# A change to a kernel

A Trainium2 kernel in raw Bass. Each change is traced through the code before it is run; then its result is given, and at the end why.

## The inputs

From the reference program:

~~~python
D_MODEL = 1024
BATCH = 1
SEQ = 1024
DEPTH = 1
HEAD_DIM = 64
SWA_Q_HEADS = 8
SWA_KV_HEADS = 2
SWA_GROUP = SWA_Q_HEADS // SWA_KV_HEADS
WINDOW = 128
BLOCK = 128
FOX_HEADS = 8
SWA_WIDTH = SWA_Q_HEADS * HEAD_DIM
SWA_KV_WIDTH = SWA_KV_HEADS * HEAD_DIM
FOX_WIDTH = FOX_HEADS * HEAD_DIM
NUM_BUCKETS = 32
MAX_DISTANCE = 128
PEER_HEADS = 8
N_KEYS = 128
N_EXPERTS = N_KEYS * N_KEYS
PEER_TOPK = 16
PEER_QDIM = 128
PEER_HALF = PEER_QDIM // 2
PEER_CHUNK = 128
N_MOD = 6
EPS = 1e-6
NEG = -1e30
IN_SPLITS = (SWA_WIDTH, SWA_KV_WIDTH, SWA_KV_WIDTH, FOX_WIDTH, FOX_WIDTH, FOX_WIDTH, FOX_HEADS, D_MODEL, D_MODEL)
IN_WIDTH = sum(IN_SPLITS)
IN_OFFSETS = tuple(int(o) for o in np.cumsum(IN_SPLITS)[:-1])
kernel_name = "gated_swa_fox_peer_hybrid"
_drawn_inputs = setup_inputs
def setup_inputs(seed: int = 0) -> dict:
    key = jax.random.key(seed)
    ks = jax.random.split(key, 20)
    f32 = jnp.float32
    nrm = lambda k, shape, s: jax.random.normal(k, shape, f32) * s
    return {
        "x": nrm(ks[0], (BATCH, SEQ, D_MODEL), 1.0),
        "c": nrm(ks[1], (BATCH, D_MODEL), 1.0),
        "norm_mix_g": 1.0 + nrm(ks[2], (DEPTH, D_MODEL), 0.02),
        "norm_ffn_g": 1.0 + nrm(ks[3], (DEPTH, D_MODEL), 0.02),
        "w_ada": nrm(ks[4], (DEPTH, D_MODEL, N_MOD * D_MODEL), 0.5 * D_MODEL ** -0.5),
        "b_ada": nrm(ks[5], (DEPTH, N_MOD * D_MODEL), 0.02),
        "w_in": nrm(ks[6], (DEPTH, D_MODEL, IN_WIDTH), D_MODEL ** -0.5),
        "b_forget": 2.0 + nrm(ks[7], (DEPTH, FOX_HEADS), 0.5),
        "sinks": nrm(ks[8], (DEPTH, SWA_Q_HEADS), 0.5),
        "w_branch_a": nrm(ks[9], (DEPTH, SWA_WIDTH, D_MODEL), SWA_WIDTH ** -0.5),
        "w_branch_b": nrm(ks[10], (DEPTH, FOX_WIDTH, D_MODEL), FOX_WIDTH ** -0.5),
        "w_out": nrm(ks[11], (DEPTH, D_MODEL, D_MODEL), D_MODEL ** -0.5),
        "rel_bias": nrm(ks[12], (NUM_BUCKETS, SWA_Q_HEADS), 0.5),
        "w_query": nrm(ks[13], (DEPTH, D_MODEL, PEER_HEADS * PEER_QDIM), D_MODEL ** -0.5),
        "sub_keys": nrm(ks[14], (DEPTH, PEER_HEADS, 2, N_KEYS, PEER_HALF), PEER_HALF ** -0.5),
        "expert_down": nrm(ks[15], (DEPTH, N_EXPERTS, D_MODEL), D_MODEL ** -0.5),
        "expert_up": nrm(ks[16], (DEPTH, N_EXPERTS, D_MODEL), 0.3),
        "final_norm_g": 1.0 + nrm(ks[17], (D_MODEL,), 0.02),
    }
def setup_inputs(seed=0):
    import zlib
    import numpy as np
    out = dict(_drawn_inputs(seed))
    spreads = {}
    factors = {'norm_mix_g': 8.0,
     'norm_ffn_g': 7.541,
     'b_ada': 4.055,
     'b_forget': 2.716,
     'sinks': 104.297,
     'rel_bias': 3.675,
     'final_norm_g': 22.616}
    for name, (base, spread) in spreads.items():
        noise = np.random.default_rng([zlib.crc32(name.encode()), seed]).standard_normal(out[name].shape)
        drawn = base * np.exp(spread * noise) if base else spread * noise
        out[name] = __import__('jax').numpy.asarray(drawn.astype(out[name].dtype))
    for name, factor in factors.items():
        out[name] = (out[name] * factor).astype(out[name].dtype)
    return out
~~~

## The kernel

This version passes the check below. Parts that the changes do not touch are left out, as marked.

~~~python
from contextlib import ExitStack
import numpy as np
import concourse.bass as bass
from concourse import mybir
F32 = mybir.dt.float32
F32R = mybir.dt.float32r
U32 = mybir.dt.uint32
BF16 = mybir.dt.bfloat16
ALU = mybir.AluOpType
ACT = mybir.ActivationFunctionType
AX = mybir.AxisListType
P = 128
D = 1024
KT = D // P
S = 1024
TT = S // P
# ... lines 17 to 22 left out
HD = 64
# ... lines 24 to 31 left out
PEER_HEADS = 8
TOPK = 16
# ... lines 34 to 41 left out
SCALE = HD ** -0.5
# ... lines 43 to 62 left out
        self.psum = ctx.enter_context(nc.psum_tensor("psum", [P, 8, HALF], F32))
        self.count = 0
    def at(self, name, shape, kb, dt=F32):
        return self.nc.alloc_sbuf_tensor_at(name, shape, dt, offset=SBUF_BASE + int(kb * 1024))
    def sem(self, name):
        return self.nc.alloc_semaphore(name)
# ... lines 69 to 77 left out
def dense_cols(h):
    return slice(h * HALF, min((h + 1) * HALF, SD))
# ... lines 80 to 108 left out
class NormEnd:
    UNITS = NH * KT
    FULL = 4
    GRP = TT // NH
    def __init__(self, nc, m, t, name, which, rows, scaled, banks, kb):
        self.nc, self.m, self.t, self.which = nc, m, t, which
        self.rows, self.scaled, self.banks = rows, scaled, banks
# ... lines 116 to 121 left out
    def turn(self, pe, u):
# ... lines 123 to 127 left out
        for i in range(self.GRP):
            mm = self.nc.tensor.transpose(self.m.psum[:, u % self.banks, i * P:(i + 1) * P],
                                          self.rows[:, self.GRP * g + i, k * P:(k + 1) * P], self.t.ident[:])
# ... lines 131 to 159 left out
def first_norm(nc, m, t, a):
# ... lines 161 to 170 left out
    rows = m.at("fn_rows", [9 * KT, P], 167)
# ... lines 172 to 180 left out
    columns = m.sem("fn_columns")
# ... lines 182 to 187 left out
    GRP = end.GRP
    with nc.Block() as block:
        @block.sync
        def _(sp):
# ... lines 192 to 199 left out
            for src, n in ((a.c, 1), (a.b_ada, 6), (a.norm_mix_g, 1), (a.norm_ffn_g, 1)):
                sp.dma_start(rows[at:at + n * KT, :], src[0].rearrange("(k p) -> k p", p=P)).then_inc(small, 16)
# ... lines 202 to 216 left out
        def _(act):
            act.wait_ge(cturned, 1)
            nc.scalar.activation(t.cols[:], m.psum[:, 6, 0:9 * KT], ACT.Copy).then_inc(columns, 1)
# ... lines 220 to 234 left out
        def _(dve):
            def scale(g):
                c = slice(GRP * g, GRP * g + GRP)
# ... lines 238 to 273 left out
        def _(pe):
            pe.wait_ge(small, 64)
            nc.tensor.transpose(m.psum[:, 6, 0:9 * KT], rows[:], t.ident[0:9 * KT, 0:9 * KT]).then_inc(cturned, 1)
# ... lines 277 to 290 left out
        mm = nc.tensor.matmul(out, l_lo(k), r_hi(k), start=False, stop=k == steps - 1)
    return mm
def projections(nc, m, t, a):
# ... lines 294 to 317 left out
    with nc.Block() as block:
# ... lines 319 to 338 left out
        def _(act):
            def split(g, u, n=P):
# ... lines 341 to 343 left out
                nc.scalar.activation(w_hi[:, u, :, 0:n], raw[:, u, :, 0:n], ACT.Copy).then_inc(hi, 1)
            def q_step(g, u):
                split(g + 1, 1 - u)
                act.wait_ge(done, g + 1)
                nc.scalar.activation(t.qkvT[:, g], m.psum[:, 2 * u:2 * u + 2], ACT.Copy).then_inc(out, 1)
# ... lines 349 to 391 left out
        def _(pool):
# ... lines 393 to 400 left out
            for n in range(MODS * KT):
# ... lines 402 to 407 left out
                for h in range(2):
                    cols = slice(h * PART, (h + 1) * PART)
# ... lines 410 to 453 left out
def values(nc, m, t, a):
    fl = m.at("v_forget", [FOX_HEADS, S], 188)
    fe = m.at("v_forget_exp", [FOX_HEADS, S], 192)
    one = m.at("v_ones", [FOX_HEADS, S], 196)
# ... lines 458 to 472 left out
    with nc.Block() as block:
        @block.sync
        def _(sp):
# ... lines 476 to 479 left out
            for g in range(2):
                for half in range(2):
                    sp.dma_start(t.kdup[half * HD:(half + 1) * HD, g], t.qkvT[g * HD:(g + 1) * HD, 4]) \
# ... lines 483 to 543 left out
def attention(nc, m, t):
# ... lines 545 to 586 left out
    before = [sum(len(g) for g in groups[:j]) for j in range(NJ + 1)]
# ... lines 588 to 614 left out
    with nc.Block() as block:
# ... lines 616 to 630 left out
        def _(pool):
            for par in range(2):
                nc.gpsimd.memset(q_st[(1 - par) * HD:(2 - par) * HD, :, par], 0.0).then_inc(q_zero, 1)
            pool.wait_ge(q_zero, 2)
            nc.gpsimd.tensor_copy(k_st[:, 0], t.qkvT[:, 10]).then_inc(k_fox, 1)
            def pair(i, last):
# ... lines 637 to 647 left out
            pairs(pool, pair)
        @block.tensor
        def _(pe):
            for sem in (scored, turned, weighted):
                pe.sem_inc(sem, 1)
            def score(i, j):
                br, par, n = JOBS[j]
                if isinstance(i, int) and i == 0 and j == 0:
                    pe.wait_ge(q_zero, 2)
                if j == 0:
                    pe.wait_ge(q_fox, i * 2 + 2)
                    pe.wait_ge(k_fox, i + 1)
                if j == FOX:
                    pe.wait_ge(q_win, i * 2 + 2)
                    pe.wait_ge(k_win, i + 1)
                after(pe, maxed, i * NJ + (j - 1))
                ks = keys(JOBS[j])
                k0, w = ks[0] * P, len(ks) * P
                for h in range(0, w, HALF):
                    x = min(HALF, w - h)
                    diag = h + x == w and br == 0
                    o = (2 * (j % 2)) * HALF + h
                    mm = nc.tensor.matmul(flat[:, o:o + x], q_st[:, br, par, n * P:(n + 1) * P],
                                          k_st[:, br, k0 + h:k0 + h + x], start=True, stop=not diag)
                    if diag:
                        mm = nc.tensor.matmul(flat[:, o + x - P:o + x], t.ident[:], t.mask[:],
                                              start=False, stop=True)
                mm.then_inc(scored, 1)
# ... lines 676 to 686 left out
            def weigh(i, j):
# ... lines 688 to 693 left out
                for y, kt in enumerate(ks):
                    col = i * P + (P + par * HD) if br == 0 else (i // 2) * HD
                    mm = nc.tensor.matmul(m.psum[:, 6 + j % 2, 0:HD], pT[:, j % 2, y * P:(y + 1) * P],
                                          t.v[:, kt, bass.ds(col, HD)], start=y == 0, stop=y == len(ks) - 1)
                mm.then_inc(weighted, 1)
            def pair(i, last):
                for j in range(NJ):
                    run(i, last, j, (score, AHEAD_S), (turn, 1), (weigh, 0))
            for j in range(AHEAD_S):
                score(0, j)
            turn(0, 0)
            pairs(pe, pair)
        @block.scalar
        def _(act):
# ... lines 708 to 717 left out
            def copy(i, j):
                copies(act, lambda o, x: nc.scalar.activation(o, x, ACT.Copy), 0, copied_a, i, j)
            def stage(br, c, sem):
                for par in range(2):
                    rows = slice(par * HD, (par + 1) * HD)
                    if not isinstance(c, int):
                        hold(act, t)
                    nc.scalar.activation(q_st[rows, br, par], t.qkvT[rows, c], ACT.Copy, scale=SCALE) \
                        .then_inc(sem, 1)
            def pair(i, last):
# ... lines 728 to 739 left out
            pairs(act, pair)
        @block.vector
        def _(dve):
# ... lines 743 to 782 left out
            def divide(i, j):
# ... lines 784 to 786 left out
                nc.vector.tensor_scalar(t.o[:, 1 - br, n, bass.ds(i * P + par * HD, HD)],
                                        m.psum[:, 6 + j % 2, 0:HD], rc[:, j:j + 1], None, ALU.mult) \
                    .then_inc(normed, 1)
            def pair(i, last):
# ... lines 791 to 797 left out
            pairs(dve, pair)
def mixing(nc, m, t, a):
# ... lines 800 to 821 left out
    with nc.Block() as block:
# ... lines 823 to 840 left out
        def _(pe):
# ... lines 842 to 850 left out
            def chunk(g, u):
# ... lines 852 to 854 left out
                for br in range(2):
                    for h in range(NH):
                        cols = slice(h * HALF, (h + 1) * HALF)
# ... lines 858 to 864 left out
        def _(act):
            for x in range(UNITS):
                c, h = divmod(x, NH)
                act.wait_ge(turned, x + 1)
                nc.scalar.activation(oT_hi[:, c, h * HALF:(h + 1) * HALF], m.psum[:, x % 8], ACT.Copy) \
                    .then_inc(o_hi, 1)
            def split(g, u):
# ... lines 872 to 874 left out
                nc.scalar.activation(w_hi[:, u], raw[:, u], ACT.Copy).then_inc(hi, 1)
            def step(g, u, last=False):
# ... lines 877 to 880 left out
                nc.scalar.activation(t.mixT_hi[:, g], mix[:, u], ACT.Copy).then_inc(m_hi, 1)
# ... lines 882 to 890 left out
        def _(dve):
            for x in range(UNITS):
                c, h = divmod(x, NH)
                cols = slice(h * HALF, (h + 1) * HALF)
# ... lines 895 to 928 left out
def out_and_norm(nc, m, t, a):
    SLOTS = 4
    GRP = TT // NH
# ... lines 932 to 955 left out
    with nc.Block() as block:
        @block.sync
        def _(sp):
            for k in range(KT):
# ... lines 960 to 962 left out
                if k >= KT - NH:
                    h = k - (KT - NH)
                    rows = slice(h * GRP * P, (h + 1) * GRP * P)
                    sp.dma_start(x[:, h * GRP:(h + 1) * GRP], a.x[0, rows, :].rearrange("(i p) n -> p i n", p=P)) \
                        .then_inc(x_landed[h], 16)
            for i in range(TT):
                sp.wait_ge(added, 2 * i + 2)
                sp.dma_start(t.x1[i * P:(i + 1) * P, :], x[:, i]).then_inc(stored[i], 16)
# ... lines 971 to 973 left out
        def _(act):
            for k in range(KT):
                act.wait_ge(w_landed[k % SLOTS], 16 * (k // SLOTS + 1))
                nc.scalar.activation(w_hi[:, k], raw[:, k % SLOTS], ACT.Copy).then_inc(hi, 1)
# ... lines 978 to 997 left out
        def _(pe):
            def product(b, i, h, k):
                rows = slice(i * P, (i + 1) * P)
                cols = slice(h * HALF, (h + 1) * HALF)
                out = m.psum[:, b]
                nc.tensor.matmul(out, t.mixT_hi[:, k, rows], w_hi[:, k, cols], start=k == 0, stop=False)
                nc.tensor.matmul(out, t.mixT_hi[:, k, rows], w_lo[:, k, cols], start=False, stop=False)
                return nc.tensor.matmul(out, t.mixT_lo[:, k, rows], w_hi[:, k, cols], start=False,
# ... lines 1006 to 1021 left out
        def _(dve):
            def scale(g):
                c = slice(GRP * g, GRP * g + GRP)
# ... lines 1025 to 1034 left out
            for g in range(NH * TT):
                i, h = divmod(g, NH)
                cols = slice(h * HALF, (h + 1) * HALF)
# ... lines 1038 to 1057 left out
        body(first + count - unroll + u, u)
def at_least(eng, sem, value):
    if not (isinstance(value, int) and value <= 0):
        eng.wait_ge(sem, value)
class Ahead:
    def __init__(self, nc, m, t, a, name, first, count):
        self.nc, self.m, self.t, self.a = nc, m, t, a
        self.first, self.count = first, count
        self.raw = m.at(name + "downT", [P, 2, KT, P], 172)
        self.hi = m.at(name + "downT_hi", [P, 2, KT, P], 180, F32R)
        self.lo = [m.at(name + "downT_lo0", [P, KT, P], 188, F32R), m.at(name + "downT_lo1", [P, KT, P], 15, F32R)]
        self.out = m.at(name + "gelu", [P, 2, SD], 7)
        self.landed = [m.sem(f"{name}downT_landed{i}") for i in range(2)]
        self.hi_done = m.sem(name + "downT_hi_done")
        self.lo_done = m.sem(name + "downT_lo_done")
        self.gelued = m.sem(name + "gelu_done")
        self.stored = [m.sem(f"{name}gelu_stored{i}") for i in range(2)]
    def load(self, sp, n, u):
        at_least(sp, self.lo_done, n - 1)
        e = n + self.first
        src = self.a.expert_downT[e] if isinstance(e, int) else \
            self.a.expert_downT[bass.ds(e, 1)].rearrange("o p k n -> (o p) k n")
        sp.dma_start(self.raw[:, u], src).then_inc(self.landed[u], 16)
    def store(self, sp, n, u):
        sp.wait_ge(self.gelued, n * 2 + 2)
        e = n + self.first
        dst = self.t.gelus[e] if isinstance(e, int) else self.t.gelus[bass.ds(e, 1), :, :].rearrange("o p c -> (o p) c")
        sp.dma_start(dst, self.out[:, u]).then_inc(self.stored[u], 16)
    def split(self, act, n, u):
        act.wait_ge(self.landed[u], (n - u) * 8 + 16)
        at_least(act, self.gelued, n * 2 - 2)
        self.nc.scalar.activation(self.hi[:, u], self.raw[:, u], ACT.Copy).then_inc(self.hi_done, 1)
    def rest(self, pool, n, u):
        pool.wait_ge(self.hi_done, n + 1)
        self.nc.gpsimd.tensor_tensor(self.lo[u][:], self.raw[:, u], self.hi[:, u].bitcast(F32), ALU.subtract) \
            .then_inc(self.lo_done, 1)
    def product(self, out, u, h, k):
        cols = dense_cols(h)
        out = quarters(out[:, 0:cols.stop - cols.start])
        mm = self.nc.tensor.matmul
        mm(out, self.hi[:, u, k], dense_of(self.t.hT_hi, k, h), start=k == 0, stop=False)
        mm(out, self.hi[:, u, k], dense_of(self.t.hT_lo, k, h), start=False, stop=False)
        return mm(out, self.lo[u][:, k], dense_of(self.t.hT_hi, k, h), start=False, stop=k == KT - 1)
    def gelu(self, act, psum, n, u, h):
        if h == 0:
            at_least(act, self.stored[u], (n - u) * 8)
        cols = dense_cols(h)
        self.nc.scalar.activation(self.out[:, u, cols], psum[:, 0:cols.stop - cols.start], ACT.Gelu) \
            .then_inc(self.gelued, 1)
    def finish(self, sp):
        for u in range(2):
            sp.wait_ge(self.stored[u], 16 * (self.count // 2))
AHEAD_HEADS = 2 * PEER_HEADS
AHEAD_ROUTING = AHEAD_HEADS + 4
AHEAD_TABLE = 48
AHEAD = AHEAD_ROUTING + AHEAD_TABLE
FRESH = N_CHUNKS - AHEAD
def routing(nc, m, t, a):
    HT = TT // 2
    ah = Ahead(nc, m, t, a, "ra_", 0, AHEAD_ROUTING)
    raw = m.at("r_raw", [P, 2, KT, P], 84)
    w_hi = m.at("r_hi", [P, 2, KT, P], 92, F32R)
    w_lo = m.at("r_lo", [P, 2, KT, P], 100, F32R)
    qT = m.at("r_qT", [P, 2, S], 108)
    knat = m.at("r_keys", [P, 2 * PEER_HEADS, HD], 116)
    kT = m.at("r_keysT", [P, PEER_HEADS, P], 120)
    left = m.at("r_left", [P, 4, P], 124)
    best = m.at("r_best", [P, 2, TT, 2, TOPK], 126)
    where = m.at("r_where", [P, 2, TT, 2, TOPK], 128, U32)
    cand = m.at("r_cand", [P, 2, HT, CANDS], 130)
    cleft = m.at("r_cand_left", [P, HT, CANDS], 132)
    low = m.at("r_low_bits", [P, 2, P], 133, U32)
    dec = m.at("r_decoded", [P, 5, P], 158)
    fpos = m.at("r_flat_place", [P, P], 160.5, U32)
    top = m.at("r_top", [P, 2, TT, TOPK], 134)
    pos = m.at("r_pos", [P, 2, TT, TOPK], 135, U32)
    ab = m.at("r_ab", [P, 2, P], 136, U32)
    abf = m.at("r_ab_float", [P, 2, P], 137)
    wf = m.at("r_where_float", [P, TT, 2, TOPK], 138)
    less = m.at("r_less", [P, TT, TOPK], 139)
    ex = m.at("r_exp", [P, TT, TOPK], 139.5)
    rsum = m.at("r_sum", [P, TT], 140)
    rinv = m.at("r_inv", [P, TT], 140.25)
    kst = m.at("r_keys_staged", [P, 2, P], 141)
    hot = m.at("r_hot", [P, 2, TT * TOPK, TOPK], 142)
    landed = [m.sem(f"r_w_landed{i}") for i in range(2)]
    keysl = m.sem("r_keys_landed")
    kturned = m.sem("r_keys_turned")
    kcopied = m.sem("r_keys_copied")
    kstaged = m.sem("r_keys_staged_done")
    hi = m.sem("r_hi_done")
    lo = m.sem("r_lo_done")
    produced = m.sem("r_produced")
    drained = m.sem("r_drained")
    scored = m.sem("r_scored")
    v1 = m.sem("r_first_values")
    x1 = m.sem("r_first_places")
    l1 = m.sem("r_left_made")
    v2 = m.sem("r_second_values")
    x2 = m.sem("r_second_places")
    cd = m.sem("r_cands")
    cv1 = m.sem("r_cand_first")
    cx1 = m.sem("r_cand_first_places")
    cl1 = m.sem("r_cand_left_made")
    cv2 = m.sem("r_cand_second")
    cx2 = m.sem("r_cand_second_places")
    bits = m.sem("r_low_bits_done")
    decd = m.sem("r_decoded_done")
    ints = m.sem("r_ints")
    floats = m.sem("r_floats")
    lessd = m.sem("r_lessed")
    expd = m.sem("r_expd")
    sums = m.sem("r_sums")
    invd = m.sem("r_invd")
    hotd = m.sem("r_hotd")
    vald = m.sem("r_vald")
    outd = m.sem("r_outd")
    H = PEER_HEADS
    N = TT * TOPK
    PAIRS_T = TT // 2
# ... lines 1178 to 1184 stand in the diff
        @block.sync
        def _(sp):
            sp.dma_start(knat[:], a.sub_keys[0].rearrange("h s k d -> k (h s) d")).then_inc(keysl, 16)
            w_q = a.w_query[0].rearrange("(k p) (c n) -> c p k n", p=P, n=P)
            def load_w(g, u):
                at_least(sp, lo, g - 1)
                sp.dma_start(raw[:, u], w_q[g]).then_inc(landed[u], 16)
            def head(g, u):
                if not (isinstance(g, int) and g >= H - 2):
                    load_w(g + 2, u)
                ah.load(sp, g * 2 + 2, 0)
                ah.store(sp, g * 2, 0)
                ah.load(sp, g * 2 + 3, 1)
                ah.store(sp, g * 2 + 1, 1)
            load_w(0, 0)
            load_w(1, 1)
            ah.load(sp, 0, 0)
            ah.load(sp, 1, 1)
            steps(sp, 0, H, 2, head)
            for n in range(AHEAD_HEADS, AHEAD_ROUTING):
                if n + 2 < AHEAD_ROUTING:
                    ah.load(sp, n + 2, n % 2)
                ah.store(sp, n, n % 2)
            ah.finish(sp)
        @block.tensor
        def _(pe):
            pe.wait_ge(keysl, 16)
            for q in range(2):
                for i in range(4):
                    h = 4 * q + i
                    mm = nc.tensor.transpose(m.psum[:, 2 + q, i * P:(i + 1) * P],
                                             knat[:, 2 * h:2 * h + 2].rearrange("p s d -> p (s d)"), t.ident[:])
                mm.then_inc(kturned, 1)
            pe.wait_ge(kcopied, 2)
            def query(g, u, unit):
                pe.wait_ge(lo, g + 1)
                for h in range(NH):
                    at_least(pe, drained, unit + (h - 1))
                    three_pass(nc, quarters(m.psum[:, h]), lambda k: w_hi[:, u, k], lambda k: w_lo[:, u, k],
                               lambda k: cols_of(t.hT_hi, k, h), lambda k: cols_of(t.hT_lo, k, h), KT) \
                        .then_inc(produced, 1)
            def ahead_half(n, u, h, unit):
                if h == 0:
                    pe.wait_ge(ah.lo_done, n + 1)
                pe.wait_ge(drained, unit - 1)
                for k in range(KT):
                    mm = ah.product(m.psum[:, h], u, h, k)
                mm.then_inc(produced, 1)
            def score(g, u, pair):
# ... lines 1234 to 1242 stand in the diff
                        mm = nc.tensor.matmul(score_at(i, s), qT[rows, u, i * P:(i + 1) * P], kst[rows, u],
                                              start=True, stop=True)
# ... lines 1245 to 1261 stand in the diff
                    ahead_half(n, n % 2, h, END_UNIT + NH * (n - AHEAD_HEADS) + h)
        @block.scalar
        def _(act):
            for q in range(2):
                act.wait_ge(kturned, q + 1)
                nc.scalar.activation(kT[:, 4 * q:4 * q + 4], m.psum[:, 2 + q].rearrange("p (h k) -> p h k", k=P),
                                     ACT.Copy).then_inc(kcopied, 1)
            def split(g, u, unit):
                act.wait_ge(landed[u], (g - u) * 8 + 16)
                at_least(act, produced, unit)
                nc.scalar.activation(w_hi[:, u], raw[:, u], ACT.Copy).then_inc(hi, 1)
            def queries(g, u, unit):
                if not (isinstance(g, int) and g < 2):
                    act.wait_ge(scored, g * PAIRS_T - PAIRS_T)
                hold(act, t)
                nc.scalar.activation(kst[:, u], kT[:, g], ACT.Copy).then_inc(kstaged, 1)
                for h in range(NH):
                    act.wait_ge(produced, unit + (h + 1))
                    nc.scalar.activation(qT[:, u, h * HALF:(h + 1) * HALF], m.psum[:, h], ACT.Copy) \
                        .then_inc(drained, 1)
            def gelu(n, u, h, unit):
                act.wait_ge(produced, unit + 1)
                ah.gelu(act, m.psum[:, h], n, u, h)
                act.wait_ge(ah.gelued, n * 2 + (h + 1))
                act.sem_inc(drained, 1)
            def softmax_exp(g):
                act.wait_ge(lessd, g + 1)
                nc.scalar.activation(ex[:], less[:], ACT.Exp).then_inc(expd, 1)
            def head(g, u):
                unit = g * UNITS + 2
                if not (isinstance(g, int) and g >= H - 2):
                    split(g + 2, u, unit)
                ah.split(act, g * 2 + 1, 1)
                gelu(g * 2, 0, 0, unit)
                gelu(g * 2, 0, 1, unit + 1)
                ah.split(act, g * 2 + 2, 0)
                gelu(g * 2 + 1, 1, 0, unit + 2)
                if not (isinstance(g, int) and g == 0):
                    softmax_exp(g - 1)
                gelu(g * 2 + 1, 1, 1, unit + 3)
                if not last(g):
                    queries(g + 1, 1 - u, unit + 4)
            act.wait_ge(kcopied, 2)
            split(0, 0, 0)
            split(1, 1, 0)
            queries(0, 0, 0)
            ah.split(act, 0, 0)
            steps(act, 0, H, 2, head)
            for n in range(AHEAD_HEADS, AHEAD_ROUTING):
                if n + 1 < AHEAD_ROUTING:
                    ah.split(act, n + 1, (n + 1) % 2)
                for h in range(NH):
                    gelu(n, n % 2, h, END_UNIT + NH * (n - AHEAD_HEADS) + h)
                    if n == AHEAD_ROUTING - 2 and h == 0:
                        softmax_exp(H - 1)
        @block.vector
        def _(dve):
            def held(g):
                if not isinstance(g, int):
                    hold(dve, t)
            def first_level(g, u, pair):
                jobs = [(i, s) for i in (2 * pair, 2 * pair + 1) for s in range(2)]
                def n(i, s):
                    return g * 2 * TT + (2 * i + s + 1)
                lf = {(i, s): left[:, 2 * (i % 2) + s] for i, s in jobs}
                if not (isinstance(g, int) and g < 2) and pair == 0:
                    dve.wait_ge(outd, g * 3 - 3)
                for i, s in jobs:
                    if s == 0 and i % 2 == 0:
                        dve.wait_ge(scored, g * PAIRS_T + (pair + 1))
                        held(g)
                    nc.vector.max(best[:, u, i, s, 0:8], score_at(i, s)).then_inc(v1, 1)
                for i, s in jobs:
                    dve.wait_ge(v1, n(i, s))
                    held(g)
                    nc.vector.max_index(where[:, u, i, s, 0:8], best[:, u, i, s, 0:8], score_at(i, s)) \
                        .then_inc(x1, 1)
                for i, s in jobs:
                    if not (isinstance(g, int) and g == 0 and pair == 0):
                        dve.wait_ge(x2, n(i, s) - 4)
                        held(g)
                    nc.vector.match_replace(lf[i, s], best[:, u, i, s, 0:8], score_at(i, s), TAKEN).then_inc(l1, 1)
                for i, s in jobs:
                    dve.wait_ge(l1, n(i, s))
                    held(g)
                    nc.vector.max(best[:, u, i, s, 8:16], lf[i, s]).then_inc(v2, 1)
                for i, s in jobs:
                    dve.wait_ge(v2, n(i, s))
                    held(g)
                    nc.vector.max_index(where[:, u, i, s, 8:16], best[:, u, i, s, 8:16], lf[i, s]).then_inc(x2, 1)
            def second_level(g, u, hf):
                tiles = range(HT * hf, HT * hf + HT)
                def n(i):
                    return g * TT + (i + 1)
                dve.wait_ge(v2, g * 2 * TT + 2 * HT * (hf + 1))
                if not (isinstance(g, int) and g == 0):
                    dve.wait_ge(cl1, g * TT + HT * (hf + 1) - TT)
                    dve.wait_ge(cx1, g * TT + HT * (hf + 1) - TT)
                held(g)
                mine = slice(HT * hf, HT * hf + HT)
                for first, rows, w, at in REGIONS:
                    s1 = best[:, u, mine, 0, first:first + rows].unsqueeze(3).to_broadcast([P, HT, rows, w])
                    s2 = best[:, u, mine, 1, 0:w].unsqueeze(2).to_broadcast([P, HT, rows, w])
                    nc.vector.tensor_tensor(
                        cand[:, hf, :, at:at + rows * w].rearrange("p t (x y) -> p t x y", y=w), s1, s2,
                        ALU.add).then_inc(cd, 1)
                dve.wait_ge(cd, g * 2 * len(REGIONS) + len(REGIONS) * (hf + 1))
                for i in tiles:
                    held(g)
                    nc.vector.max(top[:, u, i, 0:8], cand[:, hf, i % HT]).then_inc(cv1, 1)
                for i in tiles:
                    dve.wait_ge(cv1, n(i))
                    held(g)
                    nc.vector.max_index(pos[:, u, i, 0:8], top[:, u, i, 0:8], cand[:, hf, i % HT]).then_inc(cx1, 1)
                for i in tiles:
                    if not (isinstance(g, int) and g == 0 and hf == 0):
                        dve.wait_ge(cx2, n(i) - HT)
                        held(g)
                    nc.vector.match_replace(cleft[:, i % HT], top[:, u, i, 0:8], cand[:, hf, i % HT], TAKEN) \
                        .then_inc(cl1, 1)
                for i in tiles:
                    dve.wait_ge(cl1, n(i))
                    held(g)
                    nc.vector.max(top[:, u, i, 8:16], cleft[:, i % HT]).then_inc(cv2, 1)
                for i in tiles:
                    dve.wait_ge(cv2, n(i))
# ... lines 1388 to 1391 left out
                nc.vector.tensor_scalar(low[:, 0], place, 7, None, ALU.bitwise_and).then_inc(bits, 1)
                nc.vector.tensor_scalar(low[:, 1], place, 3, None, ALU.bitwise_and).then_inc(bits, 1)
                nc.vector.tensor_scalar(dec[:, 4], place, 16.0, -768.0, ALU.mult, ALU.add).then_inc(decd, 1)
                dve.wait_ge(bits, g * 3 + 2)
                nc.vector.scalar_tensor_tensor(out=dec[:, 0], in0=place, scalar=2.0, in1=low[:, 0],
                                               op0=ALU.mult, op1=ALU.subtract).then_inc(decd, 1)
                nc.vector.scalar_tensor_tensor(out=dec[:, 1], in0=low[:, 1], scalar=-0.75, in1=place,
                                               op0=ALU.mult, op1=ALU.add).then_inc(decd, 1)
                dve.wait_ge(decd, g * 6 + 3)
                nc.vector.scalar_tensor_tensor(out=dec[:, 2], in0=dec[:, 0], scalar=-16.0, in1=place,
                                               op0=ALU.add, op1=ALU.max).then_inc(decd, 1)
                nc.vector.tensor_scalar(dec[:, 3], dec[:, 1], 4.0, -96.0, ALU.mult, ALU.add).then_inc(decd, 1)
                dve.wait_ge(decd, g * 6 + 5)
                nc.vector.tensor_tensor(dec[:, 0], dec[:, 2], dec[:, 3], ALU.max).then_inc(decd, 1)
                dve.wait_ge(decd, g * 6 + 6)
                nc.vector.tensor_tensor(fpos[:], dec[:, 0], dec[:, 4], ALU.max).then_inc(bits, 1)
            def places(g, u):
                dve.wait_ge(cv2, g * TT + TT)
                nc.vector.tensor_tensor(less[:], top[:, u], top[:, u, :, 0:1].to_broadcast([P, TT, TOPK]),
                                        ALU.subtract).then_inc(lessd, 1)
                dve.wait_ge(cx2, g * TT + TT)
                flat_places(g, u)
                dve.wait_ge(bits, g * 3 + 3)
                nc.vector.tensor_scalar(ab[:, 0], fpos[:], 4, None, ALU.logical_shift_right).then_inc(ints, 1)
                nc.vector.tensor_scalar(ab[:, 1], fpos[:], 15, None, ALU.bitwise_and).then_inc(ints, 1)
                dve.wait_ge(x2, g * 2 * TT + 2 * TT)
                nc.vector.tensor_copy(wf[:], where[:, u]).then_inc(floats, 1)
                dve.wait_ge(ints, g * 2 + 2)
                nc.vector.tensor_copy(abf[:], ab[:]).then_inc(floats, 1)
                dve.wait_ge(floats, g * 2 + 2)
                for s in range(2):
                    row = t.iota[:, 0:TOPK].unsqueeze(1).to_broadcast([P, N, TOPK])
                    mine = abf[:, s].unsqueeze(2).to_broadcast([P, N, TOPK])
                    nc.vector.tensor_tensor(hot[:, s], mine, row, ALU.is_equal).then_inc(hotd, 1)
            def results(g):
                dve.wait_ge(expd, g + 1)
                nc.vector.tensor_reduce(rsum[:], ex[:], AX.X, ALU.add).then_inc(sums, 1)
                dve.wait_ge(sums, g + 1)
                nc.vector.reciprocal(rinv[:], rsum[:]).then_inc(invd, 1)
                dve.wait_ge(invd, g + 1)
                nc.vector.tensor_tensor(t.route[:, 2, :, bass.ds(g * TOPK, TOPK)], ex[:],
                                        rinv[:].unsqueeze(2).to_broadcast([P, TT, TOPK]), ALU.mult) \
                    .then_inc(outd, 1)
                for s in range(2):
                    dve.wait_ge(vald, g * 2 + (s + 1))
                    nc.vector.tensor_reduce(t.route[:, s, :, bass.ds(g * TOPK, TOPK)],
                                            hot[:, s].rearrange("p (i k) j -> p i k j", k=TOPK), AX.X, ALU.add) \
                        .then_inc(outd, 1)
            def head(g, u):
                before = not (isinstance(g, int) and g == 0)
                first_level(g, u, 0)
                if before:
                    second_level(g - 1, 1 - u, 1)
                    places(g - 1, 1 - u)
                first_level(g, u, 1)
                first_level(g, u, 2)
                first_level(g, u, 3)
                second_level(g, u, 0)
                if before:
                    results(g - 1)
            steps(dve, 0, H, 2, head)
            second_level(H - 1, (H - 1) % 2, 1)
            places(H - 1, (H - 1) % 2)
            results(H - 1)
        @block.gpsimd
        def _(pool):
            def rest(g, u):
                pool.wait_ge(hi, g + 1)
                nc.gpsimd.tensor_tensor(w_lo[:, u], raw[:, u], w_hi[:, u].bitcast(F32), ALU.subtract) \
                    .then_inc(lo, 1)
            def chosen(g):
                pool.wait_ge(hotd, g * 2 + 2)
                for s in range(2):
                    lists = wf[:, :, s, :].unsqueeze(2).to_broadcast([P, TT, TOPK, TOPK])
                    both = hot[:, s].rearrange("p (i k) j -> p i k j", k=TOPK)
                    nc.gpsimd.tensor_tensor(both, both, lists, ALU.mult).then_inc(vald, 1)
            def head(g, u):
                ah.rest(pool, g * 2 + 1, 1)
                if not (isinstance(g, int) and g >= H - 2):
                    rest(g + 2, u)
                ah.rest(pool, g * 2 + 2, 0)
                if not (isinstance(g, int) and g == 0):
                    chosen(g - 1)
            rest(0, 0)
            rest(1, 1)
            ah.rest(pool, 0, 0)
            steps(pool, 0, H, 2, head)
            for n in range(AHEAD_HEADS + 1, AHEAD_ROUTING):
                ah.rest(pool, n, n % 2)
            chosen(H - 1)
def gate_table(nc, m, t, a):
    ah = Ahead(nc, m, t, a, "ga_", AHEAD_ROUTING, AHEAD_TABLE)
    TB = TABLE_TOKENS
    GT = 4
    STEPS = AHEAD_TABLE
    GS = SD // GT // STEPS
    BS = TB // GT // GS
    out = m.at("g_table", [P, 2, P, TB], 84)
    rT = m.at("g_routeT", [P, 3, SD], 148)
    g_hi = m.at("g_hi", [P, SD], 157, F32R)
    g_lo = m.at("g_lo", [P, SD], 160, F32R)
    hot = m.at("g_hot", [P, 2, 3, GT, P], 192, F32R)
    hot1 = m.at("g_hot1", [P, 2, GT, P], 204, BF16)
    rows_made = m.sem("g_rows_made")
    rows_copied = m.sem("g_rows_copied")
    kept = m.sem("g_route_kept")
    turned = m.sem("g_turned")
    copied = m.sem("g_copied")
    hi = m.sem("g_hi_done")
    lo = m.sem("g_lo_done")
    hot1_d = m.sem("g_hot1_done")
    hot_d = m.sem("g_hot_done")
    hot_hi_d = m.sem("g_hot_hi_done")
    hotlo_d = m.sem("g_hotlo_done")
    done = m.sem("g_done")
    out_s = m.sem("g_out")
    a_done = m.sem("g_ahead_done")
    stored = t.table_stored
    def last(n):
        return isinstance(n, int) and n == STEPS - 1
    def cols(x, tok, n):
        return x[:, tok:tok + n] if isinstance(tok, int) else x[:, bass.ds(tok, n)]
    with nc.Block() as block:
        @block.tensor
        def _(pe):
            for x in range(6):
                c, h = divmod(x, NH)
                if x >= 4:
                    pe.wait_ge(copied, x - 3)
                for i in range(min(4, DT - 4 * h)):
                    mm = nc.tensor.transpose(m.psum[:, 4 + x % 4, i * P:(i + 1) * P], t.route[:, c, 4 * h + i],
                                             t.ident[:])
                mm.then_inc(turned, 1)
            for w in range(GTILES):
                if w:
                    pe.wait_ge(rows_copied, 2 * w)
                for k in range(KT):
                    out = m.psum[:, 2 + k // 4, (k % 4) * P:(k % 4 + 1) * P]
                    for part, x in enumerate((t.hT_hi, t.hT_lo)):
                        mm = nc.tensor.matmul(out, x[:, SD // QW, k, w * P:(w + 1) * P].bitcast(F32), t.ident[:],
                                              start=part == 0, stop=part == 1)
                    if k % 4 == 3:
                        mm.then_inc(rows_made, 1)
            pe.wait_ge(copied, 6)
            def group(g, y):
                pe.wait_ge(hot_hi_d, g + 1)
                pe.wait_ge(hotlo_d, g + 1)
                at_least(pe, out_s, g - 3)
                for c in range(GT):
                    o = m.psum[:, 4 + y % 4, c * P:(c + 1) * P]
                    nc.tensor.matmul(o, hot[:, y % 2, 0, c], hot[:, y % 2, 1, c], start=True, stop=False)
                    mm = nc.tensor.matmul(o, hot[:, y % 2, 0, c], hot[:, y % 2, 2, c], start=False, stop=True)
                mm.then_inc(done, 1)
            def step(n, u):
                pe.wait_ge(ah.lo_done, n + 1)
                for h in range(NH):
                    at_least(pe, ah.gelued, n * 2 + (h - 1))
                    for k in range(KT):
                        mm = ah.product(m.psum[:, h], u, h, k)
                        if k == KT - 1:
                            mm.then_inc(a_done, 1)
                        if k % 4 == 3:
                            y = h * 2 + k // 4
                            group(n * GS + y, y)
            steps(pe, 0, STEPS, 2, step)
        @block.vector
# ... lines 1558 to 1612 left out
        def _(act):
            ah.split(act, 0, 0)
            for w in range(GTILES):
                for q in range(2):
                    act.wait_ge(rows_made, 2 * w + q + 1)
                    nc.scalar.activation(t.hrows[:, w, q * HALF:(q + 1) * HALF], m.psum[:, 2 + q], ACT.Copy) \
                        .then_inc(rows_copied, 1)
            act.wait_ge(copied, 6)
            nc.scalar.activation(g_hi[:], rT[:, 2], ACT.Copy).then_inc(hi, 1)
            def step(n, q):
# ... lines 1623 to 1625 left out
                for y in range(GS):
# ... lines 1627 to 1629 left out
                    nc.scalar.activation(out[:, buf, :, tok:tok + GT],
                                         m.psum[:, 4 + y % 4].rearrange("p (c e) -> p e c", e=P), ACT.Copy) \
# ... lines 1632 to 1639 left out
        def _(sp):
            def step(n, q):
# ... lines 1642 to 1645 left out
                if q % BS == BS - 1:
                    sp.wait_ge(out_s, n * GS + GS)
                    tok = (n + 1) * (GS * GT) - TB
                    words = slice(tok * P, (tok + TB) * P) if isinstance(tok, int) else bass.ds(tok * P, TB * P)
# ... lines 1650 to 1655 left out
def experts(nc, m, t, a, out):
# ... lines 1657 to 1719 left out
    GRP = TT // NH
# ... lines 1721 to 1752 left out
    with nc.Block() as block:
        @block.sync
        def _(sp):
            def rows(src, g):
# ... lines 1757 to 1771 left out
            def load_up(g, u, c):
                at_least(sp, u_lo, g - 1)
                sp.dma_start(Uraw[:, u], rows(a.expert_up, c)).then_inc(u_land[u], 16)
# ... lines 1775 to 1805 left out
            for p in range(TT):
                i = ORDER[p]
                sp.dma_start(x1_of(p), t.x1[i * P:(i + 1) * P, :]).then_inc(x_land[p], 16)
# ... lines 1809 to 1815 left out
        def _(pe):
# ... lines 1817 to 1824 left out
            def up_part(g, q):
                c, pair = q % 2, 2 * ((q // 2 % 2) ^ 1)
                pe.wait_ge(w_lo, g - c)
                pe.wait_ge(u_lo, g - c)
                for x in range(PER):
                    at_least(pe, acc_d, g * PER + (x - 2 * PER - BANKS + 1))
                    j = PER * c + x
                    rows = slice((j // 2) * P, (j // 2 + 1) * P)
                    cols = slice((j % 2) * HALF, (j % 2 + 1) * HALF)
                    three_pass(nc, m.psum[:, 2 + x % BANKS], lambda k: W_hi[:, pair + k, rows],
                               lambda k: W_lo[:, pair + k, rows], lambda k: U_hi[:, pair + k, cols],
                               lambda k: U_lo[:, pair + k, cols], 2).then_inc(b_grp, 1)
# ... lines 1837 to 1845 left out
        def _(act):
            def downT(f):
                act.wait_ge(l_land[0], f * 16 + 16)
                at_least(act, a_done, f * 2)
                nc.scalar.activation(DT_hi[:], left[0][:], ACT.Copy).then_inc(dt_hi, 1)
# ... lines 1851 to 1855 left out
            def step(g, f, e, q, down, w):
# ... lines 1857 to 1870 left out
                nc.scalar.activation(W_hi[:, q % 4], Gc[:, q % 2], ACT.Copy).then_inc(w_hi, 1)
                act.wait_ge(u_land[q % 2], (g - q % 2) * 8 + 16)
                nc.scalar.activation(U_hi[:, q % 4], Uraw[:, q % 2], ACT.Copy).then_inc(u_hi, 1)
# ... lines 1874 to 1888 left out
        def _(dve):
# ... lines 1890 to 1921 left out
            def unit_weights(e, q):
                dve.wait_ge(r_gelu, e)
                mine = slice(e * TOPK - TOPK, e * TOPK) if isinstance(e, int) else bass.ds(e * TOPK - TOPK, TOPK)
                nc.vector.tensor_tensor(weights[:, mine], dgelu[:, (q // 4 + 1) % 2], t.row_gates[:, mine],
                                        ALU.mult).then_inc(r_weight, 1)
            def stage_weights(g, e, q):
# ... lines 1928 to 1930 left out
                mine = slice(e * TOPK, e * TOPK + TOPK) if isinstance(e, int) else bass.ds(e * TOPK, TOPK)
# ... lines 1932 to 1965 left out
            def means(g):
                c = slice(GRP * g, GRP * g + GRP)
# ... lines 1968 to 1970 left out
            def invert(g):
                c = slice(GRP * g, GRP * g + GRP)
# ... lines 1973 to 2092 left out
def build(nc, args, line_const, out):
    a = Arrays(args, line_const)
    with ExitStack() as ctx:
# ... lines 2096 to 2129 left out
        t.x1 = m.dram("x1", [S, D])
# ... lines 2131 to 2168 left out
~~~

## The check

Each version is built for the chip and then run in the instruction-level simulator with its race detector on. The run must end, and the outputs must be finite and agree with the reference within bounds. A version can fail by a data race, a semaphore race, a deadlock, NaN or inf, wrong values, a read of memory that it has not written, or a refusal by the build. The simulator fills memory that was never written with NaN and refuses most reads of bytes that still belong to an earlier tile.

## Change 1, to the kernel above

~~~diff
--- before.py
+++ after.py
@@ -1178,7 +1178,7 @@
     UNITS = 6
     END_UNIT = H * UNITS
     def score_at(i, s):
-        return m.psum[:, 4 + 2 * ((i // 2) % 2) + s, (i % 2) * P:(i % 2 + 1) * P]
+        return m.psum[:, 4 + i // 2, (2 * (i % 2) + s) * P:(2 * (i % 2) + s + 1) * P]
     def last(g):
         return isinstance(g, int) and g == H - 1
     with nc.Block() as block:
@@ -1234,9 +1234,9 @@
                 if pair == 0:
                     pe.wait_ge(kstaged, g + 1)
                     pe.wait_ge(drained, g * UNITS + 2)
-                if not (isinstance(g, int) and g == 0 and pair < 2):
-                    pe.wait_ge(x1, g * 2 * TT + (4 * pair - 4))
-                    pe.wait_ge(l1, g * 2 * TT + (4 * pair - 4))
+                if not (isinstance(g, int) and g == 0):
+                    pe.wait_ge(x1, g * 2 * TT + (4 * pair + 4 - 2 * TT))
+                    pe.wait_ge(l1, g * 2 * TT + (4 * pair + 4 - 2 * TT))
                 for i in (2 * pair, 2 * pair + 1):
                     for s in range(2):
                         rows = slice(s * HD, (s + 1) * HD)
@@ -1245,17 +1245,18 @@
                 mm.then_inc(scored, 1)
             def head(g, u):
                 unit = g * UNITS + 2
-                score(g, u, 0)
-                score(g, u, 1)
+                score(g, u, 3)
                 ahead_half(g * 2, 0, 0, unit)
-                score(g, u, 2)
                 ahead_half(g * 2, 0, 1, unit + 1)
-                score(g, u, 3)
                 ahead_half(g * 2 + 1, 1, 0, unit + 2)
                 ahead_half(g * 2 + 1, 1, 1, unit + 3)
                 if not last(g):
                     query(g + 1, 1 - u, unit + 4)
+                    for pair in range(3):
+                        score(g + 1, 1 - u, pair)
             query(0, 0, 0)
+            for pair in range(3):
+                score(0, 0, pair)
             steps(pe, 0, H, 2, head)
             for n in range(AHEAD_HEADS, AHEAD_ROUTING):
                 for h in range(NH):
~~~

### Trace

1. The hunks in order.
- Hunk 1, `score_at(i, s)`: the bank changes from `4 + 2 * ((i // 2) % 2) + s` to `4 + i // 2`, and the columns from `(i % 2) * P` to `(2 * (i % 2) + s) * P`. It touches PSUM banks 4 to 7, the matmul output in `score` and the reads in `first_level`.
- Hunk 2, `score`: the waits on `x1` and `l1` are now skipped for all of g = 0, and their value becomes `g * 16 + 4 * pair - 12`.
- Hunk 3, the PE `head` and prologue: pairs 0 to 2 of head g+1 move behind `query(g + 1, ...)`, pair 3 moves to the front of `head(g)`, and pairs 0 to 2 of head 0 follow `query(0, 0, 0)`. It touches `scored`, `kstaged`, `drained`, `produced`, `qT`, `kst`.

2. Bounds of the new address. With TT = 8, i runs 0 to 7, so the bank is 4, 4, 5, 5, 6, 6, 7, 7. The column offsets are 0, 128, 256 and 384, each 128 wide, ending at 512 fp32, one bank. Pair p owns bank 4+p alone. Banks 0 and 1 stay with `query` and `ahead_half`, and banks 2 and 3 with the key transposes. Every slot is in bounds and distinct.

3. Does `start=True` on a shared bank spoil a neighbour? Each score matmul is a single `start=True, stop=True` group. The Trainium skill, "PSUM — Partial Sum Buffer", states that the first-matmul flag clears the written-bits of the bank and leaves the data. Nothing accumulates here, so all four slices keep their values.

4. Reuse of a bank, PE write against DVE read. `first_level(g, u, pair)` reads `score_at` in `max` (`v1`), `max_index` (`x1`) and `match_replace` (`l1`), with counts `n(i, s) = g * 16 + 2i + s + 1`. The last job of pair p in head g-1 has count 16(g-1) + 4p + 4, which equals 16g + 4p - 12.
- g = 1, pair 0: the wait is 4, the four jobs of (0, pair 0).
- g = 1, pair 3: the wait is 16.
- g = 4, pair 2: the wait is 60 = 48 + 12.
- g = 7, pair 3: the wait is 112 = 7 · 16.

The `max` reads precede `x1` through `dve.wait_ge(v1, n(i, s))`. For g = 0 no score has used the banks yet. The new waits match the last readers exactly.

5. `scored` counts. The PE order is still (0,0), (0,1), (0,2), (0,3), (1,0) and so on, so `dve.wait_ge(scored, g * PAIRS_T + (pair + 1))` names the right pair. In `queries(g)`, `act.wait_ge(scored, g * PAIRS_T - PAIRS_T)` asks for 4(g-1), all of head g-2, the last reader of `kst[:, u]` and `qT[:, u]`. That overwrite stays ordered.

6. Moved reads of `qT` and `kst`. `score(g + 1, 1 - u, 0)` waits `kstaged >= g + 2` and `drained >= 6(g+1) + 2`. Each head but the last adds four gelu and two query increments to `drained`, after two from `queries(0)`. So 8 for g+1 = 1 is the second copy in `queries(1, 1, 6)`. Pairs 1, 2 and 3 stand behind that wait in the PE stream. In the prologue, `drained >= 2` covers `queries(0, 0, 0)`. No read comes before its write.

7. Can the new order deadlock? Prologue: `query(0)` gives `produced` 2, ACT gives `drained` 2, and pairs 0 to 3 of head 0 run with no DVE wait.
- `query(1)` needs `lo >= 2` from the pool prologue and `drained` 5 then 6. ACT `queries(1)` needs `produced` 7 and 8, both issued before the scores.
- `score(1, 0..2)` needs `l1` 4, 8, 12, which DVE head 0 reaches from `scored` 1 to 3. `score(1, 3)` needs 16, from `scored` 4.
- DVE head 1 runs (1,0), `second_level(0)`, `places(0)`, (1,1) to (1,3), `second_level(1, 1, 0)`, then `results(0)`, which needs `expd` 1 and `vald` 2.
- ACT head 1 reaches `softmax_exp(0)` after `gelu(3, 1, 0)`. That needs PE past `score(1, 3)` and `ah.lo_done >= 4`, which pool gives before `chosen(0)`. `lessd` 1 comes from `places(0)`, which needs only `scored` 5.
- `score(2, 0..2)` needs `l1` 20, 24, 28, all reached before `results(0)`. `first_level(2, 0, 0)` waits `outd >= 3` from its own stream.
- Last head: `score(7, 3)` needs 112, reached in DVE head 6 before `results(5)`.

No cycle appears.

8. The matmul operands against the new bank. The printed lines are `rows = slice(s * HD, (s + 1) * HD)` and `nc.tensor.matmul(score_at(i, s), qT[rows, u, ...], kst[rows, u], start=True, stop=True)`. With HD = 64, s = 0 reads partitions 0 to 63 and s = 1 reads partitions 64 to 127. The Trainium skill, "TensorE: Matmul & The Clock Gate", states that the row position of a tile follows the start partition of the operands, and that matmuls in distinct row groups run concurrently. So s = 0 and s = 1 are two row tiles that overlap in time.

9. Which banks do these two row tiles write? Before the change the bank carried `+ s`: pair 0 wrote (0,0) to bank 4, (0,1) to bank 5, (1,0) to bank 4 and (1,1) to bank 5, so each bank saw one row tile only. After the change, pair 0 writes:
- (0,0), rows 0 to 63, to bank 4, columns 0 to 127;
- (0,1), rows 64 to 127, to bank 4, columns 128 to 255;
- (1,0), rows 0 to 63, to bank 4, columns 256 to 383;
- (1,1), rows 64 to 127, to bank 4, columns 384 to 511.

Every output spans all 128 partitions, so all four quadrants of bank 4 are shared.

10. Does anything separate them? The loop `for i ... for s in range(2)` holds no wait, and the only increment, `mm.then_inc(scored, 1)`, comes after the fourth matmul. The Trainium skill, "PSUM — Partial Sum Buffer", states that different row tiles may not access one bank at the same time and that software has to synchronise them. It also states that two such writes of one tiling mode into one bank and quadrant raise the collision error, whatever the columns. Matmuls complete in program order, but they still overlap while running, so that order does not keep the two writes apart. This is a PSUM bank conflict between (0,0) and (0,1).

11. Weighing. Bounds, written-bits, the DVE handover, semaphore counts, moved reads and progress all close in steps 2 to 7. One fault stands: adjacent matmuls from different row tiles write the same bank with no wait between them. It is first met in `score(0, 0, 0)` of the prologue and recurs in every pair, on every schedule. The forecast is a data race in the form of a PSUM bank conflict; a refusal at build for the same cause ranks second.

Verdict before the run: it fails with a data race (chance of passing: 17 in 100).

### Result

The version failed with a data race.

~~~text
PsumBankConflict: PSUM bank conflict (core 0): PE WRITE(psum) and the earlier PE WRITE(psum) both use PSUM bank 4, partitions 0-31, and nothing orders them: the earlier instruction is PE instruction #3815 and engine PE is only synchronized with PE instructions through #3814. PSUM collision: two Tensor Engine matmuls from different row tiles (stationary operands at SBUF partitions 0 and 64, tiling mode 64x128) write the same PSUM bank quadrant (partitions 0-127 and 0-127) without ordering. The PE array runs different row tiles of one tiling mode concurrently; on trn2 this is NRT error 1004 (PSUM_COLLISION) at 4 or more fp32 columns per matmul and silently wrong sums at 1-2 columns.
Prior Instruction I-6419 :  PE Matmult wait:S[r_drained]>=2 out=[dt.float32@psum_set+2048:[[4096, 128], [1, 128]]] in=[dt.float32@r_keys_staged_6189_set:[[256, 64], [1, 128]], dt.float32@r_qT_6169_set:[[2048, 64], [1, 128]]] start_tensor_calc=True stop_tensor_calc=True tile_size=(64, 128) tile_position=(0, 0) 
Current Instruction I-6420 :  PE Matmult out=[dt.float32@psum_set+2176:[[4096, 128], [1, 128]]] in=[dt.float32@r_keys_staged_6189_set+16384:[[256, 64], [1, 128]], dt.float32@r_qT_6169_set+131072:[[2048, 64], [1, 128]]] start_tensor_calc=True stop_tensor_calc=True tile_size=(64, 128) tile_position=(64, 0) 
~~~

## Trying a fix

Steps 9 and 10 found it: I-6419 is (0,0), offset 2048, keys at partition 0; I-6420 is (0,1), offset 2176, partition 64, both bank 4. Hunk 1 dropped `+ s`. Completion of the row-0 pair must precede row 64; `kturned` is idle then.

~~~diff
--- before.py
+++ after.py
@@ -1238,7 +1238,10 @@
                     pe.wait_ge(x1, g * 2 * TT + (4 * pair + 4 - 2 * TT))
                     pe.wait_ge(l1, g * 2 * TT + (4 * pair + 4 - 2 * TT))
-                for i in (2 * pair, 2 * pair + 1):
-                    for s in range(2):
-                        rows = slice(s * HD, (s + 1) * HD)
+                for s in range(2):
+                    rows = slice(s * HD, (s + 1) * HD)
+                    if s == 1:
+                        mm.then_inc(kturned, 1)
+                        pe.wait_ge(kturned, g * PAIRS_T + (pair + 3))
+                    for i in (2 * pair, 2 * pair + 1):
                         mm = nc.tensor.matmul(score_at(i, s), qT[rows, u, i * P:(i + 1) * P], kst[rows, u],
                                               start=True, stop=True)
~~~

Each pair keeps its bank, and both s = 0 matmuls finish before s = 1 starts. `kturned` stands at 2 after the transposes, so head g, pair p waits for 4g + p + 3, an increment already issued by PE. Both ACT waits on it precede `kcopied` 2, for which PE waits, so no semaphore race follows. The wait cannot deadlock. The remaining risk is a fault in the moved scores or left-out lines that the conflict hid. Chance of passing: 88 in 100.

The patched version passed the check.

The run confirms that a wait between the two row halves removes the conflict, and that reusing `kturned` brings no race or deadlock; the patched version was not run on a chip. It cures the fault: in each pair, both s = 0 matmuls complete before s = 1 starts. The overlap of the two row tiles inside a pair is given up. The banks and the early scores of the change stay.

## Why change 1 failed

The deciding rule, from the Trainium skill's "PSUM — Partial Sum Buffer" and restated by the message: different row tiles of one tiling mode must not write one bank quadrant unsynchronised. The same split into two row halves stands in the earlier passing kernel. There `+ s` gave each row tile its own bank, so no wait was needed.

A chip would be harmed: at 128 columns the message gives error 1004 (not run on a chip).

The trace in hindsight. Steps 8 to 10 decided it, and they hold. The conflict is reported at the first two matmuls of `score(0, 0, 0)`, where step 11 expected it.

In step 10, "whatever the columns" holds for where the columns lie, not for how many there are: the message gives the error at 4 or more fp32 columns per matmul and silently wrong sums at 1-2.

The result settles the doubt in step 11: the build accepted the kernel and the simulator objected. The patched version keeps the `x1` and `l1` waits and the moved scores, which agrees with steps 4 and 7. Step 4 rested on left-out lines for earlier users of banks 4 to 7 at g = 0, and step 7 on the unprinted `steps` and `hold`.

To carry over. When a change packs more matmul outputs into one PSUM bank, check the start partition of each matmul's SBUF operands: matmuls from different row tiles of one tiling mode that write one bank quadrant need to be ordered, for example by a wait or an explicit drain between them, or their outputs moved, for example to separate banks, even at disjoint columns.
